# A change to a kernel

A Trainium2 kernel in raw Bass. Each change is traced through the code before it is run; then its result is given, and at the end why.

## The inputs

From the reference program:

~~~python
D_MODEL = 1024
BATCH = 1
SEQ = 256
DEPTH = 2
HEAD_DIM = 64
CONV_CH = 512
CONV_K = 3
FOX_HEADS = 8
FOX_WIDTH = FOX_HEADS * HEAD_DIM
EVEN_IN = 3 * CONV_CH + 3 * FOX_WIDTH + FOX_HEADS
Q_BLOCK = 128
NSA_GROUPS = 4
NSA_HPG = 4
NSA_HEADS = NSA_GROUPS * NSA_HPG
NSA_WIDTH = NSA_HEADS * HEAD_DIM
NSA_KV = NSA_GROUPS * HEAD_DIM
CMP_LEN = 32
CMP_STRIDE = 16
SLC_LEN = 64
SLC_TOPN = 16
WINDOW = 512
SLC_QCHUNK = 16
ODD_IN = NSA_WIDTH + 6 * NSA_KV + 3 * NSA_HEADS
REL_BUCKETS = 32
REL_MAX_DIST = 128
PEER_HEADS = 8
PEER_NKEYS = 128
PEER_EXPERTS = PEER_NKEYS * PEER_NKEYS
PEER_QDIM = 128
PEER_TOPK = 16
PEER_CHUNK = 128
N_EVEN = (DEPTH + 1) // 2
N_ODD = DEPTH // 2
EPS = 1e-6
NEG_INF = -1e30
FORCE_SCORE = 1e6
N_HEADS = D_MODEL // HEAD_DIM
SWA_Q_HEADS = N_HEADS // 2
SWA_KV_HEADS = max(1, SWA_Q_HEADS // 4)
MOBA_HEADS = N_HEADS - SWA_Q_HEADS
SWA_WIDTH = SWA_Q_HEADS * HEAD_DIM
SWA_KV_WIDTH = SWA_KV_HEADS * HEAD_DIM
MOBA_WIDTH = MOBA_HEADS * HEAD_DIM
def setup_inputs(seed=0):
    out = dict(first_inputs(seed))
    for name, value in second_inputs(seed + 1).items():
        if name != "x":
            out[name + "_2"] = value
    return out
def setup_inputs(seed=0):
    import zlib
    import numpy as np
    out = dict(_drawn_inputs(seed))
    spreads = {}
    factors = {'ada_b': 3.166,
     'even_q_g': 8.0,
     'even_k_g': 8.0,
     'odd_b_gate': 48.79,
     'odd_q_g': 8.0,
     'odd_k_g': 8.0,
     'odd_cmp_pos': 4.393,
     'ada_b_2': 2.764,
     'mix_b_in_2': 5.7,
     'attn_sinks_2': 4.736,
     'group_gain_2': 8.207,
     'rel_table': 4.234}
    for name, (base, spread) in spreads.items():
        noise = np.random.default_rng([zlib.crc32(name.encode()), seed]).standard_normal(out[name].shape)
        drawn = base * np.exp(spread * noise) if base else spread * noise
        out[name] = jnp.asarray(drawn.astype(out[name].dtype))
    for name, factor in factors.items():
        out[name] = (out[name] * factor).astype(out[name].dtype)
    return out
~~~

## The kernel

This version passes the check below. Parts that the changes do not touch are left out, as marked.

~~~python
import math
from contextlib import ExitStack
import numpy as np
import concourse.bass as bass
from concourse import mybir
F32 = mybir.dt.float32
F32R = mybir.dt.float32r
U32 = mybir.dt.uint32
ALU = mybir.AluOpType
ACT = mybir.ActivationFunctionType
AX = mybir.AxisListType
P = 128
S = 256
TT = S // P
D = 1024
KD = D // P
HD = 64
# ... lines 18 to 20 left out
FMAX = 3.0e38
# ... lines 22 to 29 left out
NCMP = 15
# ... lines 31 to 46 left out
NVEC = 30
# ... lines 48 to 74 left out
PHASES = ["mix0", "peer0", "mix1", "peer1", "ffn0", "hyb0", "ffn1", "ffn2", "hyb1", "ffn3"]
# ... lines 76 to 78 left out
def program(nc, xT, par, tab, vrow, cond, ada, stream, out):
    phases = PHASES
    start = {}
    units = 0
    for ph in phases:
# ... lines 84 to 89 left out
    split0, nsplit = {}, 0
    for ph in PHASES:
        split0[ph] = nsplit
# ... lines 93 to 95 left out
    for ph in PHASES:
# ... lines 97 to 101 left out
    for ph in PHASES[4:]:
        norm_no[ph] = k
        k += 2
    with ExitStack() as ctx:
# ... lines 106 to 111 left out
        def sem(name):
            return ctx.enter_context(nc.semaphore(name))
# ... lines 114 to 117 left out
        ps = [ctx.enter_context(nc.psum_tensor(f"ps{i}", [P, 512], F32)) for i in range(8)]
        x = sb("x", [P, KD, S])
        hT = sb("hT", [P, KD, S])
        ring = sb("ring", [P, SLOTS, UNIT])
        mods = sb("mods", [P, NVEC, KD])
        prm = sb("prm", [P, NPAR])
        stat = sb("stat", [P, 2, S])
        acol = sb("acol", [P, KD])
        small = sb("small", [P, 64])
        tok = sb("tok", [P, 48])
        arena = sb("arena", [P, NE, S])
# ... lines 129 to 141 left out
        ident, ones, bd, iota = pc("ident"), pc("ones"), pc("bd"), pc("iota")
        eps = small[:, 0:1]
        sq = cut(KD * S).rearrange("p (a b) -> p a b", a=KD)
# ... lines 145 to 238 left out
        xparts = over("norm_parts", "score", [P, 2, KD, S])
# ... lines 240 to 246 left out
        xt = x[:].rearrange("p a b -> p (a b)").rearrange("p (t d) -> p t d", t=TT)
        yt = gtmp[:].rearrange("p a b -> p (a b)").rearrange("p (t d) -> p t d", t=TT)
        hyb_yt = over("turned_outputs", "score", [P, TT, D], dt=F32)
        junk = sq.rearrange("p a b -> p (a b)").rearrange("p (q n) -> p q n", q=4)
# ... lines 251 to 253 left out
        x_sum, x_half, x_root, x_inv = tok[:, 10:14], tok[:, 14:16], tok[:, 16:18], tok[:, 18:20]
# ... lines 255 to 273 left out
        ada_read = sem("ada_read")
        x_ready = sem("x_ready")
# ... lines 276 to 278 left out
        mid_ready = sem("mid_ready")
        h_ready = sem("h_ready")
# ... lines 281 to 321 left out
        osq_ready = sem("osq_ready")
# ... lines 323 to 332 left out
        y_halved = sem("y_halved")
        y_rooted = sem("y_rooted")
        x_squared = sem("x_squared")
# ... lines 336 to 342 stand in the diff
        y_bank = sem("y_bank")
        pq_ready = sem("pq_ready")
        ps_ready = sem("ps_ready")
# ... lines 346 to 364 left out
        xlo_ready = sem("xlo_ready")
# ... lines 366 to 376 left out
        def late_phase(ph):
            return PHASES.index(ph) >= 4
# ... lines 379 to 388 left out
        def hx(kt):
            return ps[4 + kt // 2][:, kt % 2 * S:(kt % 2 + 1) * S]
# ... lines 391 to 437 left out
        def _(sp):
# ... lines 439 to 470 left out
            for tt in range(TT):
                sp.wait_ge(x_ready, KD * (len(phases) - 1) + 4 * (tt + 1))
                sp.dma_start(out[tt * P:(tt + 1) * P, :], xt[:, tt, :]).then_inc(out_done, 16)
            sp.wait_ge(out_done, 16 * TT)
        @block.tensor
        def _(pe):
            def products(out, unit, rhs, it=0, per=0, m=P, h_from=None, freed=None):
                w = slot_of(unit)
                wait_unit(pe, unit, it, per)
                for kt in range(KD):
                    if h_from is not None:
                        pe.wait_ge(h_ready, h_from + kt + 1)
# ... lines 483 to 486 left out
            def products_split(out, unit, n, xh, xl, it=0, per=0, x_from=None):
                hi, lo = (w.rearrange("p (k n) -> p k n", k=KD) for w in parts_of(unit, n))
                pe.wait_ge(wlo_ready, it * per + (n + 1))
                for kt in range(KD):
                    if x_from is not None and kt % 2 == 0:
                        pe.wait_ge(xlo_ready, x_from + kt // 2 + 1)
# ... lines 493 to 496 left out
            def products_first(banks, unit, n, x_from, h_from):
                parts = [[w.rearrange("p (k n) -> p k n", k=KD) for w in parts_of(unit + e, n + e)] for e in range(3)]
                pe.wait_ge(wlo_ready, n + 2)
                for kt in range(KD):
                    pe.wait_ge(h_ready, h_from + kt + 1)
# ... lines 502 to 511 left out
                for e, (out, (hi, lo)) in enumerate(zip(banks, parts)):
                    for kt in range(KD):
                        if e == 0:
                            pe.wait_ge(xlo_ready, x_from + kt + 1)
# ... lines 516 to 528 left out
            def busy(k, bank=ps[3]):
                for _ in range(k):
                    pe.matmul(bank[:, 0:P], ones, ones, start=True, stop=True)
            def sum_two(no, q):
                pe.wait_ge(sq_ready, 4 * no + q + 1)
                for kt in (2 * q, 2 * q + 1):
                    mm = pe.matmul(ps[0][:, 0:S], ones, sq[:, kt, :], start=(kt == 0), stop=(kt == KD - 1))
                if q == 3:
                    mm.then_inc(ss_ready, 1)
# ... lines 538 to 553 stand in the diff
                    toks = slice(tt * P, (tt + 1) * P)
                    for b in range(2):
                        cols = slice(b * 512, (b + 1) * 512)
# ... lines 557 to 563 left out
            def head_norm(c, bank=ps[3]):
                pe.wait_ge(hn_sq, c + 1)
                pe.wait_ge(hn_std, c + 1)
                pe.matmul(bank[:, 0:S], bd, hsq, start=True, stop=True).then_inc(hn_ss, 1)
            def scores(g, k, inst):
                pe.wait_ge(neg_ready, g + k + 1)
                h = slice(inst["half"] * HD, inst["half"] * HD + HD)
                bank = ps[4 + k % 2]
# ... lines 572 to 585 left out
            def turn(g, k, inst):
                bank, pr = ps[6 + k % 2], prob[:, k % 2]
# ... lines 588 to 643 left out
            def mix0(u):
# ... lines 645 to 706 left out
            def mix1(u):
# ... lines 708 to 721 left out
                def scores1(k):
                    inst, bank = mix1_insts[k], ps[4 + k % 3]
# ... lines 724 to 735 left out
                def turn1(k):
                    bank, pr = ps[4 + k % 3], prob3[k % 3]
# ... lines 738 to 861 left out
            def hyb(ph, l, u):
# ... lines 863 to 910 left out
                        for j in range(2):
                            out_row(j, (0,))
                    attend_pair(g, causal, ((o_read, r + 1),))
# ... lines 914 to 925 stand in the diff
                pe.wait_ge(wlo_ready, n + 19)
# ... lines 927 to 933 stand in the diff
                    pe.wait_ge(ffn_h, it * 4 + (NF * no + c + 1))
                    for w in range(2):
                        products_split(ps[2 * (c % 2) + w][:, 0:S], u + 2 * c + w, n + 2 * c + w,
                                       xparts[:, 0], xparts[:, 1], it, 8)
                pe.wait_ge(ffn_h, NF * no + 2)
                products_first([ps[w][:, 0:S] for w in range(3)], u, n, xlo0[ph], KD * norm_no_h[ph])
                products_split(ps[3][:, 0:S], u + 3, n + 3, xparts[:, 0], xparts[:, 1])
# ... lines 941 to 945 left out
                    pe.wait_ge(hlo_ready, NF * no + f + 1)
                    spread(u + f, n + f, f)
# ... lines 948 to 954 stand in the diff
                def query(hd):
                    products(ps[hd % 2][:, 0:S], u + hd, h, h_from=KD * norm_no_h[ph] if hd == 0 else None)
# ... lines 957 to 978 left out
                def expert_first(k):
# ... lines 980 to 987 left out
                    for kt in range(KD):
                        if kt % 2 == 0:
                            pe.wait_ge(xlo_ready, xlo0[ph] + kt // 2 + 1)
# ... lines 991 to 1032 left out
                if l:
                    for k in range(NE - 8, NE - 2):
                        if k == NE - 6:
                            pe.wait_ge(x_back, 16 * (l + 1))
                            for kt in range(KD):
                                for tt in range(TT):
                                    mm = pe.transpose(ps[2 * tt + kt // 4][:, kt % 4 * P:(kt % 4 + 1) * P],
                                                      x[:, kt, tt * P:(tt + 1) * P], ident)
                            mm.then_inc(x_turned, 1)
                        spread_t(u + k, n + k, a + k, 0, 0, False, False)
                    k = NE - 2
                    pe.wait_ge(wlo_ready, n + k + 2)
# ... lines 1045 to 1051 stand in the diff
                for b in range(2):
                    pe.wait_ge(y_act, b + 1)
                    pe.wait_ge(y_dve, b + 1)
                    for k in range(4 * b, 4 * b + 4):
                        for tt in range(TT):
                            c0 = (k % 2) * S + tt * P
                            mm = pe.transpose(ps[k // 2][:, c0:c0 + P], ysb[:, tt, k * P:(k + 1) * P], ident)
                        if k % 2:
                            mm.then_inc(y_turned, 1)
# ... lines 1061 to 1067 stand in the diff
                    busy(13, ps[4])
                if ph == "mix0":
                    pe.wait_ge(tab_ready, 1)
# ... lines 1071 to 1088 left out
        def _(act):
# ... lines 1090 to 1093 left out
            def have(func):
                act.drain()
                nc.scalar.activation(small[:, 30:31], eps, func)
            def norm_in(no, ph):
                i = phases.index(ph)
                have(ACT.Sqrt)
                for q in range(4):
                    if i:
                        act.wait_ge(x_ready, KD * (i - 1) + 2 * q + 2)
                    nc.scalar.activation(sq[:, 2 * q:2 * q + 2, :], x[:, 2 * q:2 * q + 2, :], ACT.Square).then_inc(sq_ready, 1)
                act.wait_ge(ss_ready, no + 1)
                nc.scalar.activation(stat[:, 0], ps[0][:, 0:S], ACT.Sqrt, bias=eps, scale=1.0 / D).then_inc(std_ready, 1)
                if ph.startswith("peer"):
                    have(ACT.Gelu_apprx_tanh)
            def shift(ph, vec):
# ... lines 1109 to 1133 stand in the diff
                def y_square(k):
                    if ph.startswith("hyb"):
                        act.wait_ge(y_mixed, 4 * int(ph[-1]) + k + 1)
# ... lines 1137 to 1143 left out
                    nc.scalar.activation(junk[:, k, :], y, ACT.Square, accum_out=y_sum[:, k:k + 1]).then_inc(y_squared, 1)
                def y_rooted_of(tt):
                    act.drain()
                    act.wait_ge(y_halved, TT * no + tt + 1)
                    nc.scalar.activation(y_root[:, tt:tt + 1], y_sum[:, 2 * tt + 1:2 * tt + 2], ACT.Sqrt,
                                         bias=y_half[:, tt:tt + 1], scale=1.0 / D).then_inc(y_rooted, 1)
                y_square(0)
# ... lines 1151 to 1166 stand in the diff
                    wait_used(act, unit_last - 3 + min(k, 1))
                    high(start[nxt] + k, split0[nxt] + k)
            def head_norm(c, bank, n=S, b=0, sums=ps[3]):
                nc.scalar.activation(hsq[:, 0:n], bank[:, 0:n], ACT.Square).then_inc(hn_sq, 1)
                act.wait_ge(hn_ss, c + 1)
                nc.scalar.activation(hstd[:, b, 0:n], sums[:, 0:n], ACT.Sqrt, bias=eps, scale=1.0 / HD).then_inc(hn_std, 1)
            def exps(g, k, inst):
# ... lines 1174 to 1176 left out
                for tt in range(TT):
                    cols = slice(tt * NCMP, (tt + 1) * NCMP) if n else (slice(0, P) if tt == 0 else slice(P, TW))
                    a = nc.scalar.activation(prob[:, b, cols], neg[:, b, cols], ACT.Exp, bias=negm[:, b, tt:tt + 1],
                                             scale=-1.0, accum_out=rows[:, b, tt:tt + 1])
# ... lines 1181 to 1199 left out
            def mix0(u):
# ... lines 1201 to 1209 left out
                nc.scalar.activation(ftmp[0:8, 3, :], ftmp[0:8, 2, :], ACT.Ln, bias=1.0).then_inc(logf_act, 1)
# ... lines 1211 to 1237 left out
            def mix1(u):
# ... lines 1239 to 1253 left out
                def exps1(k):
                    act.wait_ge(neg_ready, g + k + 3)
                    b = k % 3
                    for tt in range(TT):
                        cols = slice(tt * NCMP, (tt + 1) * NCMP) if mix1_insts[k]["kind"] == 0 else full_cols(tt)
                        a = nc.scalar.activation(prob3[b][:, cols], neg3[b][:, cols], ACT.Exp, bias=negm3[:, b, tt:tt + 1],
                                                 scale=-1.0, accum_out=rows3[:, b, tt:tt + 1])
# ... lines 1261 to 1268 left out
                def filled(j):
# ... lines 1270 to 1284 left out
                    elif j == 15:
                        act.wait_ge(hn_ss, hn + 9)
                        nc.scalar.activation(hstd[:, 0, 0:2 * NCMP], ps[3][:, 3 * P:3 * P + 2 * NCMP], ACT.Sqrt, bias=eps,
                                             scale=1.0 / HD).then_inc(hn_std, 1)
# ... lines 1289 to 1298 left out
                    elif j in (30, 31):
# ... lines 1300 to 1302 left out
                        nc.scalar.activation(hstd, ps[7 if p else 2][:].rearrange("p (a b) -> p a b", a=2), ACT.Sqrt, bias=eps,
                                             scale=1.0 / HD).then_inc(hn_std, 1)
# ... lines 1305 to 1313 left out
            def hyb(ph, l, u):
# ... lines 1315 to 1329 left out
                def gained(r):
                    chunk = r // 2 + 4 * (r % 2)
# ... lines 1332 to 1334 left out
                for i in range(4):
# ... lines 1336 to 1339 left out
                    nxt = b + 4 if i < 3 else b + 3
# ... lines 1341 to 1376 left out
            def ffn(ph, no, u):
# ... lines 1378 to 1406 left out
            def peer(ph, l, u):
# ... lines 1408 to 1433 left out
                def rows_hot(g, it=0, per=0):
# ... lines 1435 to 1438 left out
                    nc.scalar.activation(hot[:, g % 2, 2, :, :], hot_sq[:, g % 2, 2, :, :], ACT.Relu, bias=1.0,
                                         scale=-1.0).then_inc(hot2_ready, 1)
# ... lines 1441 to 1478 left out
                nc.scalar.activation(cond_late, cond_late, ACT.Silu).then_inc(c_ready, 1)
# ... lines 1480 to 1485 left out
                for k in range(NE - ends, NE - 2):
# ... lines 1487 to 1489 left out
                    if l and k >= NE - 6:
                        if k == NE - 6:
                            act.wait_ge(x_turned, 1)
                            have(ACT.Sqrt)
                        e = k - NE + 6
                        c = nc.scalar.copy(piece_of(xt, e), ps[e][:, :])
                        if e == 3:
                            c.then_inc(xt_ready, 1)
                if l:
# ... lines 1499 to 1512 stand in the diff
                    nc.scalar.copy(ysb[:, 0, b * 512:(b + 1) * 512], ps[4 + b][:]).then_inc(y_act, 1)
            act.wait_ge(setup_done, 1)
            act.wait_ge(c_in, 16)
# ... lines 1516 to 1528 stand in the diff
                elif ph == "mix1":
                    mix1(u)
                elif ph.startswith("peer"):
                    peer(ph, int(ph[-1]), u)
                elif ph.startswith("ffn"):
                    ffn(ph, int(ph[-1]), u)
# ... lines 1535 to 1540 left out
        def _(dve):
            V = nc.vector
            def low(unit, n, it=0, per=0):
                hi, lo = parts_of(unit, n)
                dve.wait_ge(whi_ready, it * per + (n + 1))
                V.tensor_tensor(out=lo, in0=raw_of(unit), in1=hi, op=ALU.subtract).then_inc(wlo_ready, 1)
            def norm_low(ph, xl, xh, freed=None):
                for q in range(4):
# ... lines 1549 to 1553 left out
                    V.tensor_tensor(out=xl[:, 2 * q:2 * q + 2, :], in0=hT[:, 2 * q:2 * q + 2, :],
                                    in1=xh[:, 2 * q:2 * q + 2, :], op=ALU.subtract).then_inc(xlo_ready, 1)
            def norm_in(ph, vec, gain):
# ... lines 1557 to 1561 left out
                for kt in range(KD):
                    V.scalar_tensor_tensor(out=hT[:, kt, :], in0=x[:, kt, :], scalar=acol[:, kt:kt + 1], in1=stat[:, 1],
                                           op0=ALU.mult, op1=ALU.mult).then_inc(mid_ready, 1)
            def gain_of(ph):
                vec = vec_of(ph)
                V.scalar_tensor_tensor(out=acol[:], in0=mods[:, vec + 1, :], scalar=1.0,
                                       in1=pc("pre", KD * ((norm_no[ph] - 4) // 2), KD), op0=ALU.add, op1=ALU.mult)
            def gate_columns(ph):
                hybrid = ph.startswith("hyb")
                V.scalar_tensor_tensor(out=gate_cols[:, int(hybrid)], in0=mods[:, vec_of(ph) + 2, :], scalar=1.0 if hybrid else 0.5,
                                       in1=pc("post", KD * ((norm_no[ph] - 4) // 2), KD), op0=ALU.mult,
                                       op1=ALU.mult).then_inc(gate_made, 1)
# ... lines 1574 to 1597 stand in the diff
                else:
                    wait_used(dve, start[ph] + phase_units(ph) - 1)
            def add_gated(ph):
                nxt = next_ffn(ph)
                for k in range(2):
                    low(start[nxt] + k, split0[nxt] + k)
# ... lines 1604 to 1606 left out
                def gated(k):
                    y_arrived(ph, k)
                    V.tensor_tensor(out=piece_of(yt, k), in0=ps[Y_BANK[k // 2][k % 2]][:, :],
                                    in1=row[:, k % 2 * 512:(k % 2 + 1) * 512], op=ALU.mult)
# ... lines 1611 to 1626 stand in the diff
                more = ph != phases[-1]
                row = row_of(ph)
                nxt = next_ffn(ph)
                gated = hyb_yt if hybrid else yt
                for k in range(2 if nxt else 0):
                    low(start[nxt] + k, split0[nxt] + k)
                dve.wait_ge(*row_arrived(ph))
                def mix(k):
# ... lines 1635 to 1637 left out
                    V.scalar_tensor_tensor(out=piece_of(yt, k), in0=ps[HYB_OUT[1][k // 2][k % 2]][:, :],
                                           scalar=o_inv[:, 2 + k // 2:3 + k // 2], in1=piece_of(yt, k),
                                           op0=ALU.mult, op1=ALU.add).then_inc(y_mixed, 1)
# ... lines 1641 to 1653 left out
                def add(k):
                    V.scalar_tensor_tensor(out=piece_of(xt, k), in0=piece_of(gated, k), scalar=y_inv[:, k // 2:k // 2 + 1],
                                           in1=piece_of(xt, k), op0=ALU.mult, op1=ALU.add).then_inc(x_ready, 2)
                if hybrid:
                    mix(0)
                    dve.drain()
                    gate(0)
                    mix(1)
# ... lines 1662 to 1668 stand in the diff
                    mix(3)
                    y_halved_of(1)
                    add(1)
                    gate(2)
                    dve.drain()
                    gate(3)
# ... lines 1675 to 1682 stand in the diff
                    y_halved_of(1)
# ... lines 1684 to 1698 stand in the diff
                return ps[bank + n // 2][:, (n % 2) * S:(n % 2 + 1) * S]
            def add_plain(ph, vec):
                turned = ph.startswith("peer")
# ... lines 1702 to 1705 left out
                for n in range(KD):
                    if turned:
                        dve.wait_ge(y_turned, 4 * int(ph[-1]) + n // 2 + 1)
                    V.scalar_tensor_tensor(out=x[:, n, :], in0=y_of(n, 0 if turned else 4), scalar=mods[:, vec + 2, n:n + 1], in1=x[:, n, :],
                                           op0=ALU.mult, op1=ALU.add).then_inc(x_ready, 1)
                dve.drain()
            def head_norm(c, out, bank, gcol, n=S, b=0):
# ... lines 1713 to 1716 left out
                V.scalar_tensor_tensor(out=out, in0=bank[:, 0:n], scalar=gcol, in1=hrec[:, 0:n],
                                       op0=ALU.mult, op1=ALU.mult).then_inc(hn_out, 1)
            def lowest(g, k, inst):
                wait_alone(dve, s_ready, g + k + 1)
                b = k % 2
                bank = ps[4 + b]
                first = inst.get("sink", FMAX)
                for tt in range(TT):
                    if inst["kind"] == "cmp":
                        cols = slice(tt * NCMP, (tt + 1) * NCMP)
                        o = (1 - tt) * P + CMP_LEN - 1
                        bias = nb[:, inst["nb"], inst["half"], o:o + 16 * (NCMP - 1) + 1:16]
                    else:
                        cols = slice(0, P) if tt == 0 else slice(P, TW)
                        if inst.get("row"):
                            bias = pc("cmask")[:, cols]
                        else:
                            bias = nb[:, inst["nb"], inst["half"], P:2 * P] if tt == 0 else nb[:, inst["nb"], inst["half"], 0:S]
# ... lines 1735 to 1754 left out
            def take_outputs(pairs, chunk, bank=2):
                dve.wait_ge(o_done, pairs)
                V.tensor_copy(oT[0:HD, chunk, :], ps[bank][0:HD, 0:S])
                V.tensor_copy(oT[HD:P, chunk, :], ps[bank + 1][HD:P, 0:S]).then_inc(o_read, 1)
            def ada_unit(c, k, n, cond_row):
# ... lines 1760 to 1766 left out
                V.tensor_tensor_reduce(out=w, in0=w, in1=cond_row, scale=1.0, scalar=0.0, op0=ALU.mult, op1=ALU.add,
                                       accum_out=vsum[:, c, k:k + 1]).then_inc(ada_used, 1)
            def ada_take(v, c):
                dve.drain()
                V.tensor_tensor(out=mods[:, v, :], in0=vsum[:, c, :],
                                in1=pc("adab").rearrange("p (v k) -> p v k", v=NVEC)[:, v, :], op=ALU.add).then_inc(ada_read, 1)
# ... lines 1773 to 1777 left out
            def mix0(u):
# ... lines 1779 to 1849 left out
            def mix1(u, vec):
# ... lines 1851 to 1867 left out
                def lowest1(k):
                    inst, bank, b = mix1_insts[k], ps[4 + k % 3], k % 3
# ... lines 1870 to 1876 left out
                    for tt in range(TT):
                        if inst["kind"] == 0:
                            cols, bias = slice(tt * NCMP, (tt + 1) * NCMP), nb_cmp[:, c, f, tt, :]
                        else:
                            cols, tile = full_cols(tt), nb4[c % 4]
                            bias = tile[:, f, P:2 * P] if tt == 0 else tile[:, f, 0:S]
# ... lines 1883 to 1906 left out
                V.tensor_scalar(g3[:, 0, :, 0], g3[:, 0, :, 0], pc("rowmask"), None, ALU.mult).then_inc(gate_ready, 1)
# ... lines 1908 to 1926 left out
                for n in range(KD):
                    add_piece(24 + n, ps[n]).then_inc(x_ready, 1)
                dve.drain()
            def hyb(ph, l, u):
                bcol = prm[:, COL["mixb"][0] + 13 * l:COL["mixb"][0] + 13 * l + 13]
                def project(out, bank, col, scale):
                    V.tensor_scalar(out, bank[:, 0:S], col, scale, ALU.add, ALU.mult).then_inc(q_ready, 1)
# ... lines 1934 to 1950 left out
                def gained_low(r):
                    chunk = r // 2 + 4 * (r % 2)
                    dve.wait_ge(og_ready, KD * l + r + 1)
                    V.scalar_tensor_tensor(out=og[:, 1, chunk, :], in0=oT[:, chunk, :], scalar=prm[:, g0 + chunk:g0 + chunk + 1],
                                           in1=og[:, 0, chunk, :], op0=ALU.mult, op1=ALU.subtract).then_inc(og_low, 1)
                for i in range(4):
# ... lines 1957 to 1971 left out
                    wait_used(dve, b + 1)
                    project(ks[:, 0], ps[0], b5[:, i, :], 1.0)
# ... lines 1974 to 1985 stand in the diff
                    take_outputs(r + 1, i + 4)
                gained_low(6)
                gained_low(7)
                u, n = u + 14, n + 11
                low(u + 3, n + 3)
                low(u + 4, n + 4)
                dve.wait_ge(og_std, l + 1)
                V.reciprocal(o_inv, o_root).then_inc(og_inv, 1)
# ... lines 1994 to 1996 left out
            def ffn(ph, no, u):
                n = split0[ph]
                m = ADA_FFN + 32 * no
                for f in range(NF):
# ... lines 2001 to 2012 left out
                    V.tensor_tensor(out=hid[:, e, :], in0=ps[2 * e + 1][:, 0:S], in1=sl[:, e, :],
                                    op=ALU.mult).then_inc(ffn_h, 1)
                    low(g + 4, k + 4)
                    dve.wait_ge(hhi_ready, NF * no + f + 1)
                    V.tensor_tensor(out=hparts[:, 1, f, :], in0=hid[:, e, :], in1=hparts[:, 0, f, :],
                                    op=ALU.subtract).then_inc(hlo_ready, 1)
# ... lines 2019 to 2031 left out
            def peer(ph, l, u):
# ... lines 2033 to 2049 left out
                def gates(tt):
# ... lines 2051 to 2056 left out
                    V.tensor_tensor(out=e3, in0=e3, in1=r_rec.unsqueeze(2).to_broadcast([P, PH, TOPK]),
                                    op=ALU.mult).then_inc(route_ready, 1)
# ... lines 2059 to 2186 left out
                def activations_low(j, k, it=0, per=0):
                    dve.wait_ge(ahi_ready, it * per + (k + 1))
                    V.tensor_tensor(out=alo[:, k % 2, :], in0=arena[:, j, :], in1=ahi[:, k % 2, :],
                                    op=ALU.subtract).then_inc(alo_ready, 1)
# ... lines 2191 to 2242 left out
            V.tensor_scalar(tabs[0:32, h0:h0 + 512], tabs[0:32, h0:h0 + 512], -1.0, None, ALU.mult).then_inc(tab_ready, 1)
            for k in range(KD):
                ada_unit(1, k, KD + k, cond_early)
                if k == 3:
                    dve.wait_ge(std_ready, 1)
                    V.reciprocal(stat[:, 1], stat[:, 0])
            ada_take(1, 1)
            dve.drain()
            for ph in phases:
# ... lines 2252 to 2258 stand in the diff
                    mix0(u)
                elif ph == "mix1":
                    mix1(u, vec)
                elif ph.startswith("peer"):
                    peer(ph, int(ph[-1]), u)
                elif ph.startswith("ffn"):
# ... lines 2265 to 2274 left out
        def _(pool):
            G = nc.gpsimd
            def low(unit, n):
                hi, lo = parts_of(unit, n)
                pool.wait_ge(whi_ready, n + 1)
                G.tensor_tensor(out=lo, in0=raw_of(unit), in1=hi, op=ALU.subtract).then_inc(wlo_ready, 1)
            def bias(e, f, head):
                pool.dma_start(nb[:, e, f, :], bias_tiles[head]).then_inc(bias_in[e], 16)
            def mix0():
# ... lines 2284 to 2291 left out
            def mix1():
                g = att0["mix1"]
                pool.wait_ge(x_ready, KD * phases.index("mix1"))
# ... lines 2295 to 2306 left out
                def blocks(a):
                    pool.wait_ge(kv_raw, 2 * a + 2)
                    for c in range(2):
                        src = kcv[:, 2 * a + c, :]
                        toks = bass.AP(src.tensor, src.offset, [list(src.ap[0]), [1, CMP_LEN], [16, NCMP]])
                        G.tensor_tensor(out=blk[:, a, :, c, :], in0=toks,
                                        in1=pc("pos", a * CMP_LEN, CMP_LEN).unsqueeze(2).to_broadcast([P, CMP_LEN, NCMP]),
                                        op=ALU.add).then_inc(blk_ready, 1)
# ... lines 2315 to 2321 left out
                    load(c)
                    keep(c)
            def hyb(ph, l):
# ... lines 2325 to 2335 stand in the diff
            def row_in(ph):
                pool.dma_start(row_of(ph), gate_home[row_no(ph):row_no(ph) + 1, :].to_broadcast([P, D])).then_inc(row_arrived(ph)[0], 16)
            def peer(ph, l):
                pool.wait_ge(x_ready, KD * phases.index(ph))
# ... lines 2340 to 2342 left out
                G.memset(arena[:, DIRECT:NE - 8, :], 1.0).then_inc(ones_ready, 1)
                wait_used(pool, start[ph] + PH + DIRECT - 1)
                G.memset(arena[:, NE - 8:NE, :], 1.0).then_inc(ones_ready, 1)
# ... lines 2346 to 2359 left out
                pool.dma_start(cond_late, cond[0:1, l * D:(l + 1) * D].to_broadcast([P, D])).then_inc(c_late_in, 16)
# ... lines 2361 to 2371 left out
            def ffn(ph, no):
                if no == 0:
                    pool.wait_ge(x_ready, KD * phases.index(ph))
                    pool.dma_start(cond_ffn, cond[0:1, D:2 * D].to_broadcast([P, D])).then_inc(c_late_in, 16)
# ... lines 2376 to 2412 left out
def vec_of(ph):
    return 3 * PHASES.index(ph)
norm_no_h = {ph: i for i, ph in enumerate(PHASES)}
# ... lines 2416 to 2437 left out
def weight_stream(a):
# ... lines 2439 to 2457 left out
    def ffn(l, n):
# ... lines 2459 to 2548 left out
~~~

## The check

Each version is built for the chip and then run in the instruction-level simulator with its race detector on. The run must end, and the outputs must be finite and agree with the reference within bounds. A version can fail by a data race, a semaphore race, a deadlock, NaN or inf, wrong values, a read of memory that it has not written, or a refusal by the build. The simulator fills memory that was never written with NaN and refuses most reads of bytes that still belong to an earlier tile. The race detector takes semaphore waits and drains, with what follows from them, as order. Queue order serves between TensorE's matmuls and transposes, except in the row-tile case below; on another engine it does not order a compute instruction's write after an earlier compute instruction's read, whatever the distance. It also counts as data races, when nothing orders them, two engines on one PSUM bank and 32-partition quadrant, reads included; two matmuls from different row tiles of one tiling mode into one bank and quadrant; and two Pool instructions in which different Q7 cores both read or both write the same 16 partitions, the cores being counted from each operand's start partition. A wait on an engine's compute instruction covers its earlier compute instructions. Most reads of SBUF or PSUM bytes last written under another tensor's name are refused, padding included.

## Change 1, to the kernel above

~~~diff
--- before.py
+++ after.py
@@ -336,7 +336,8 @@
         x_halved = sem("x_halved")
         x_rooted = sem("x_rooted")
         x_scaled = sem("x_scaled")
-        hx_ready = sem("hx_ready")
+        row_scaled = sem("row_scaled")
+        osq_added = sem("osq_added")
         x_turned = sem("x_turned")
         xt_ready = sem("xt_ready")
         h_free = sem("h_free")
@@ -538,16 +539,20 @@
             def sum_squares(no):
                 for q in range(4):
                     sum_two(no, q)
-            def turn_x(no, bank):
+            def turn_x(ph, bank):
+                i = PHASES.index(ph)
                 for tt in range(TT):
-                    pe.wait_ge(x_scaled, TT * no + tt + 1)
                     for kt in range(KD):
-                        mm = pe.matmul(hx(kt)[:, tt * P:(tt + 1) * P], xt[:, tt, kt * P:(kt + 1) * P], stat[:, tt, 0:P],
-                                       start=True, stop=True)
-                        if tt and kt % 2:
-                            mm.then_inc(hx_ready, 1)
-                    if tt == 0:
-                        busy(3, bank)
+                        if kt % 4 == 0:
+                            pe.wait_ge(x_ready, KD * (i - 1) + (4, 6, 6, 8)[2 * tt + kt // 4])
+                        if kt == 6 and tt == 0 and i == 4:
+                            pe.wait_ge(x_ready, KD * i)
+                        pe.transpose(hx(kt)[:, tt * P:(tt + 1) * P], xt[:, tt, kt * P:(kt + 1) * P], ident)
+                busy(6, bank)
+                for tt in range(TT):
+                    pe.wait_ge(x_scaled, TT * (i - 4) + tt + 1)
+                    pe.matmul(ps[3 - tt][:, 0:P], x_inv[:, tt:tt + 1].to_broadcast([P, P]), ident,
+                              start=True, stop=True).then_inc(row_scaled, 1)
             def finish(unit, n, banks, lhs):
                 parts = [parts_of(unit + e, n + e) for e in range(2)]
                 for tt in range(TT):
@@ -914,12 +919,11 @@
                 for j in range(2):
                     out_row(j, (1,))
                 out_row(2, range(TT))
-                pe.wait_ge(osq_ready, KD * (l + 1))
+                pe.wait_ge(osq_added, 6 * (l + 1))
                 for grp in range(2):
                     for tt in range(TT):
-                        for kt in range(4):
-                            mm = pe.matmul(ps[3][:, 2 * grp + tt:2 * grp + tt + 1], sq[:, 4 * grp + kt, tt * P:(tt + 1) * P],
-                                           ones[:, 0:1], start=(kt == 0), stop=(kt == 3))
+                        mm = pe.matmul(ps[3][:, 2 * grp + tt:2 * grp + tt + 1], sq[:, 4 * grp, tt * P:(tt + 1) * P],
+                                       ones[:, 0:1], start=True, stop=True)
                 mm.then_inc(og_sum, 1)
                 for j in range(3, 6):
                     out_row(j, range(TT))
@@ -927,7 +931,7 @@
                 pe.wait_ge(og_low, KD * (l + 1))
                 finish(u + 20, n + 17, HYB_OUT[1], lambda e, part, toks: og[:, part, 6 + e, toks])
                 pe.wait_ge(first_mixed, l + 1)
-                busy(12, ps[0])
+                busy(14, ps[0])
             def ffn(ph, no, u):
                 n = split0[ph]
                 def column(c, it):
@@ -948,7 +952,8 @@
                 pe.wait_ge(hlo_ready, NF * (no + 1))
                 pe.wait_ge(wlo_ready, n + NF)
                 finish(u + NF - 2, n + NF - 2, Y_BANK, lambda e, part, toks: hparts[:, part, NF - 2 + e, toks])
-                busy(12)
+                if ph != phases[-1]:
+                    busy(12, ps[1])
             def peer(ph, l, u):
                 h = lambda kt: hT[:, kt, :]
                 keys = pc("keys", l * NE, NE)
@@ -1045,7 +1050,7 @@
                     pe.wait_ge(alo_ready, a + k + 2)
                     finish(u + k, n + k, Y_BANK, lambda e, part, toks: (alo if part else ahi)[:, e, toks])
                     pe.wait_ge(xt_ready, 1)
-                    busy(8)
+                    busy(6, ps[1])
                     return
                 for k in range(NE - 4, NE):
                     spread_t(u + k, n + k, a + k, 0, 0, False, k == NE - 1)
@@ -1061,7 +1066,7 @@
             pe.wait_ge(params_in, 48)
             for ph in phases:
                 if late_phase(ph):
-                    turn_x(PHASES.index(ph) - 4, ps[0] if phases[phases.index(ph) - 1].startswith("hyb") else ps[3])
+                    turn_x(ph, ps[0] if phases[phases.index(ph) - 1].startswith("hyb") else ps[1])
                 elif ph != "peer1":
                     sum_squares(norm_no[ph])
                 if ph != "mix0" and not late_phase(ph):
@@ -1109,25 +1114,21 @@
                 n = norm_no_h[ph]
                 for kt in range(KD):
                     act.wait_ge(mid_ready, KD * n + kt + 1)
-                    nc.scalar.activation(hT[:, kt, :], hT[:, kt, :], ACT.Identity, bias=mods[:, vec, kt:kt + 1]).then_inc(h_ready, 1)
-            def turned_in(ph):
-                no = PHASES.index(ph) - 4
-                for kt in range(KD):
-                    act.wait_ge(hx_ready, 4 * no + kt // 2 + 1)
                     out = xparts[:, 0, kt, :] if ph.startswith("ffn") else hT[:, kt, :]
-                    nc.scalar.activation(out, hx(kt), ACT.Identity, bias=mods[:, vec_of(ph), kt:kt + 1],
-                                         scale=acol[:, kt:kt + 1]).then_inc(h_ready, 1)
-                if ph.startswith("ffn"):
-                    have(ACT.Silu)
+                    nc.scalar.activation(out, hT[:, kt, :], ACT.Identity, bias=mods[:, vec, kt:kt + 1]).then_inc(h_ready, 1)
             def x_square(ph, k):
                 act.wait_ge(x_ready, KD * PHASES.index(ph) + 2 * (k + 1))
                 nc.scalar.activation(junk[:, k, :], piece_of(xt, k), ACT.Square, accum_out=x_sum[:, k:k + 1]).then_inc(x_squared, 1)
-            def x_rooted_of(ph, tt):
-                no = PHASES.index(ph) - 3
+            def x_first_half(ph):
+                act.wait_ge(x_ready, KD * PHASES.index(ph) + 4)
+                nc.scalar.activation(junk[:, 0:2, :], xt[:, 0, :].rearrange("p (q n) -> p q n", q=2), ACT.Square,
+                                     accum_out=x_sum[:, 0:1])
                 act.drain()
-                act.wait_ge(x_halved, TT * no + tt + 1)
-                nc.scalar.activation(x_root[:, tt:tt + 1], x_sum[:, 2 * tt + 1:2 * tt + 2], ACT.Sqrt,
-                                     bias=x_half[:, tt:tt + 1], scale=1.0 / D).then_inc(x_rooted, 1)
+                nc.scalar.activation(x_root[:, 0:1], x_sum[:, 0:1], ACT.Sqrt, bias=eps, scale=1.0 / D).then_inc(x_rooted, 1)
+            def x_second_half(ph):
+                act.drain()
+                act.wait_ge(x_halved, PHASES.index(ph) - 2)
+                nc.scalar.activation(x_root[:, 1:2], x_sum[:, 3:4], ACT.Sqrt, bias=x_half[:, 1:2], scale=1.0 / D).then_inc(x_rooted, 1)
             def norm_out(ph, unit_last):
                 no = PHASES.index(ph) - 4
                 more = ph != phases[-1]
@@ -1151,16 +1152,13 @@
                 y_square(1)
                 y_rooted_of(0)
                 y_square(2)
-                if more:
-                    x_square(ph, 0)
                 y_square(3)
                 y_rooted_of(1)
                 if more:
-                    x_square(ph, 1)
-                    x_rooted_of(ph, 0)
+                    x_first_half(ph)
                     x_square(ph, 2)
                     x_square(ph, 3)
-                    x_rooted_of(ph, 1)
+                    x_second_half(ph)
             def next_high(ph, unit_last):
                 nxt = next_ffn(ph)
                 for k in range(3 if nxt else 0):
@@ -1499,14 +1497,12 @@
                     nxt = next_ffn(ph)
                     for k in range(2):
                         high(start[nxt] + k, split0[nxt] + k)
-                    x_square(ph, 0)
-                    x_square(ph, 1)
-                    x_rooted_of(ph, 0)
+                    x_first_half(ph)
                     x_square(ph, 2)
                     wait_used(act, u + NE - 2)
                     high(start[nxt] + 2, split0[nxt] + 2)
                     x_square(ph, 3)
-                    x_rooted_of(ph, 1)
+                    x_second_half(ph)
                     return
                 wait_used(act, u + NE - 1)
                 for b in range(2):
@@ -1516,13 +1512,13 @@
             nc.scalar.activation(cond_early, cond_early, ACT.Silu).then_inc(c_ready, 1)
             act.wait_ge(params_in, 48)
             for ph in phases:
-                if late_phase(ph):
-                    turned_in(ph)
-                else:
+                if not late_phase(ph):
                     norm_in(norm_no[ph], ph)
-                    if ph == "mix0":
-                        act.wait_ge(ada_read, 2)
-                    shift(ph, vec_of(ph))
+                if ph == "mix0":
+                    act.wait_ge(ada_read, 2)
+                shift(ph, vec_of(ph))
+                if ph.startswith("ffn"):
+                    have(ACT.Silu)
                 u = start[ph]
                 if ph == "mix0":
                     mix0(u)
@@ -1574,24 +1570,26 @@
             def halved(out, sums, semaphore, count, signal):
                 dve.wait_ge(semaphore, count)
                 V.tensor_scalar(out, sums, 1.0 / D, EPS, ALU.mult, ALU.add).then_inc(signal, 1)
-            def x_halved_of(ph, tt):
+            def x_halved_of(ph):
                 no = PHASES.index(ph) - 3
-                halved(x_half[:, tt:tt + 1], x_sum[:, 2 * tt:2 * tt + 1], x_squared, 4 * no + 2 * tt + 1, x_halved)
+                halved(x_half[:, 1:2], x_sum[:, 2:3], x_squared, 2 * no + 1, x_halved)
             def x_scaled_of(ph, tt):
                 no = PHASES.index(ph) - 3
                 dve.wait_ge(x_rooted, TT * no + tt + 1)
-                V.reciprocal(x_inv[:, tt:tt + 1], x_root[:, tt:tt + 1])
-                dve.drain()
-                V.tensor_scalar(stat[:, tt, 0:P], ident, x_inv[:, tt:tt + 1], None, ALU.mult).then_inc(x_scaled, 1)
+                V.reciprocal(x_inv[:, tt:tt + 1], x_root[:, tt:tt + 1]).then_inc(x_scaled, 1)
             def turned_in(ph):
                 vec = vec_of(ph)
-                for q in range(4):
-                    dve.wait_ge(h_ready, KD * norm_no_h[ph] + 2 * q + 2)
-                    for kt in (2 * q, 2 * q + 1):
-                        V.tensor_scalar(hT[:, kt, :], hx(kt), acol[:, kt:kt + 1], mods[:, vec, kt:kt + 1], ALU.mult, ALU.add)
-                    dve.drain()
-                    V.tensor_tensor(out=xparts[:, 1, 2 * q:2 * q + 2, :], in0=hT[:, 2 * q:2 * q + 2, :],
-                                    in1=xparts[:, 0, 2 * q:2 * q + 2, :], op=ALU.subtract).then_inc(xlo_ready, 2)
+                for tt in range(TT):
+                    dve.wait_ge(row_scaled, TT * (PHASES.index(ph) - 4) + tt + 1)
+                    V.tensor_copy(stat[:, 0, tt * P:(tt + 1) * P], ps[3 - tt][:, 0:P])
+                dve.drain()
+                for kt in range(KD):
+                    V.scalar_tensor_tensor(out=hT[:, kt, :], in0=hx(kt), scalar=acol[:, kt:kt + 1], in1=stat[:, 0, :],
+                                           op0=ALU.mult, op1=ALU.mult).then_inc(mid_ready, 1)
+                for kt in range(KD if ph.startswith("ffn") else 0):
+                    dve.wait_ge(h_ready, KD * norm_no_h[ph] + kt + 1)
+                    V.scalar_tensor_tensor(out=xparts[:, 1, kt, :], in0=hT[:, kt, :], scalar=mods[:, vec, kt:kt + 1],
+                                           in1=xparts[:, 0, kt, :], op0=ALU.add, op1=ALU.subtract).then_inc(xlo_ready, 1)
             def y_arrived(ph, k):
                 if k < 3:
                     dve.wait_ge(y_bank, 3 * row_no(ph) + k + 1)
@@ -1611,16 +1609,13 @@
                     dve.drain()
                 def add(k):
                     V.tensor_tensor(out=piece_of(xt, k), in0=piece_of(xt, k), in1=piece_of(yt, k), op=ALU.add).then_inc(x_ready, 2)
-                for k in range(3):
+                for k in range(4):
                     gated(k)
                     add(k)
-                x_halved_of(ph, 0)
-                gated(3)
                 x_scaled_of(ph, 0)
-                add(3)
-                x_halved_of(ph, 1)
+                x_halved_of(ph)
+                low(start[nxt] + 2, split0[nxt] + 2)
                 x_scaled_of(ph, 1)
-                low(start[nxt] + 2, split0[nxt] + 2)
             def add_normed(ph):
                 no = PHASES.index(ph) - 4
                 hybrid = ph.startswith("hyb")
@@ -1662,7 +1657,6 @@
                     y_halved_of(0)
                     dve.drain()
                     gate(1)
-                    low(start[nxt] + 2, split0[nxt] + 2)
                     mix(2)
                     y_scale(0)
                     add(0)
@@ -1675,8 +1669,6 @@
                 else:
                     y_halved_of(0)
                     gate(0)
-                    if nxt:
-                        low(start[nxt] + 2, split0[nxt] + 2)
                     gate(1)
                     y_scale(0)
                     add(0)
@@ -1684,15 +1676,14 @@
                     add(1)
                     gate(2)
                     gate(3)
-                if more:
-                    x_halved_of(ph, 0)
                 y_scale(1)
                 add(2)
+                add(3)
                 if more:
                     x_scaled_of(ph, 0)
-                add(3)
-                if more:
-                    x_halved_of(ph, 1)
+                    x_halved_of(ph)
+                    if nxt:
+                        low(start[nxt] + 2, split0[nxt] + 2)
                     x_scaled_of(ph, 1)
                 dve.drain()
             def y_of(n, bank=4):
@@ -1974,12 +1965,15 @@
                     if i < 3:
                         wait_used(dve, b + 2)
                         project(qs[:, 0], ps[1], b3[:, i + 1, :], -SCALE)
+                    if i == 3:
+                        low(b + 3, m + 3)
                     take_outputs(r, i)
                     dve.wait_ge(bias_in[1], i * 32 + 32 * (bias0[ph] + 1))
                     g = g + 2
                     for k in range(2):
                         lowest(g, k, causal[k])
-                    low(b + 4 if i < 3 else b + 3, m + 3)
+                    if i < 3:
+                        low(b + 4, m + 3)
                     for k in range(2):
                         normalize(g, k, causal[k])
                     low(b + 5 if i < 3 else b + 4, m + 4)
@@ -2252,7 +2246,7 @@
                 vec = vec_of(ph)
                 if not late_phase(ph):
                     norm_in(ph, vec, pc("norm", KD * norm_no[ph], KD))
-                elif ph.startswith("ffn"):
+                else:
                     turned_in(ph)
                 u = start[ph]
                 if ph == "mix0":
@@ -2325,11 +2319,19 @@
                 pool.wait_ge(x_ready, KD * phases.index(ph))
                 if l == 0:
                     pool.dma_start(vr[0:1, :, :, :], vrow).then_inc(vr_in, 16)
+                def add_squares(r):
+                    pool.wait_ge(osq_ready, KD * l + r + 1)
+                    first, chunk = 4 * (r % 2), r // 2 + 4 * (r % 2)
+                    G.tensor_tensor(out=sq[:, first, :], in0=sq[:, first, :], in1=sq[:, chunk, :], op=ALU.add).then_inc(osq_added, 1)
                 for i in range(4):
                     for e in range(2):
                         pool.wait_ge(o_read, i * 2 + (e + pair0[ph] - 1))
                         for f in range(2):
                             bias(e, f, i + (16 + 4 * f) if e == 0 else i * 2 + (24 + f))
+                    for r in (2 * i - 2, 2 * i - 1) if i >= 2 else ():
+                        add_squares(r)
+                add_squares(6)
+                add_squares(7)
             def row_out(ph, col):
                 row = gate_home[row_no(ph):row_no(ph) + 1, :]
                 pool.dma_start(row.rearrange("a (k p) -> p (a k)", p=P), col, allow_slow_non_contiguous=True).then_inc(row_home, 16)
~~~

### Trace

1. Hunks in order.
- `hx_ready` goes; `row_scaled` and `osq_added` are new.
- PE `turn_x`: transposes of `xt` into ps[4..7] behind `x_ready`; `busy(6)`; broadcast matmuls of `x_inv` into ps[3], ps[2].
- PE hyb: waits on `osq_added`, one matmul per ps[3] column; `busy(14, ps[0])`.
- PE ffn, peer1 and main loop: `busy` moves from ps[3] to ps[1].
- ACT: `shift` serves all phases; `x_first_half` and `x_second_half` use `junk[:, 0:2]` and `x_sum`.
- DVE: new `x_halved`/`x_squared` counts; `turned_in` reads ps[3], ps[2], `hx`, writes `stat[:, 0]`, `hT`, `xparts[:, 1]`; `low(+2)` moves later in `add_normed`; in hyb `low(b + 3)` moves earlier.
- Pool: `add_squares` sums `sq` chunks in place.

2. `x_ready` counts in `turn_x`. `add(k)` adds 2. The passing `x_square(ph, k)` waits `KD * index + 2 * (k + 1)`, so phase j raises the count from 8j to 8j+8. For ffn0 (i = 4) the base is 24 and the waits are 28, 30, 30, 32. `piece_of` is left out; the output DMA's `4 * (tt + 1)` makes pieces 0 and 1 token tile 0. Tile 0 needs 28; tile 1, kt 0–3 is piece 2 and needs 30; kt 4–7 needs 32. For ffn3 (i = 9) the waits are 68, 70, 70, 72. The `xt` reads are all ordered.

3. Do the transposes overwrite a bank that is still being read? `hx(kt)` is ps[4 + kt//2]. In peer1 `x_turned` fills ps[0..3] and ACT copies them out (`xt_ready`). `Y_BANK` and `HYB_OUT` are left out. In `add_gated`, DVE runs `gated(k)` before `add(k)`, so 28 covers banks of pieces 0 and 1, and 30 covers piece 2. The extra wait at kt == 6, `KD * i` = 32, covers `gated(3)` before ps[7] is written. In `add_normed` all `gate`, `mix` and `y_scale(1)` precede `add(2)`, and `y_scale(1)` follows ACT's `y_square(3)` by way of `y_rooted`; so base+6 covers every y read. Before that only kt 0–3 (ps[4], ps[5]) are written at base+4, which covers `add(1)` and tile 0's reads. Whether ps[4], ps[5] hold tile 0's outputs depends on the unprinted tables.

4. `x_squared` and `x_halved`. Increments now come from k = 2 and 3 only, 2 per phase, starting at peer1 (`no` = 0). `2 * no + 1` is 1 for peer1, 3 for ffn0, 11 for hyb1's successor count at `no` = 5; each is met by `x_square(ph, 2)`. `x_halved` rises once per phase: ACT waits `index - 2`, which is 1 at peer1 and 6 at hyb1. Correction: `no` = 5 is hyb1 itself (index 8), the last phase with `more`. `x_scaled` gives 1, 2 in peer1, and `turn_x` at i = 4 waits 1, 2. The counts agree.

5. A wait cycle from the moved `low`? In `add_gated`, `low(+2)` waits `whi_ready` from ACT's `high(+2)`, which comes after `x_square(ph, 2)` and before `x_second_half`. DVE issues `x_halved_of` before that `low`, so ACT's `x_halved` wait is met. In `add_normed` the place of `next_high` on ACT is left out; `low(+0)`, `low(+1)` open `add_normed` and need it already, and the passing `low(+2)` stood before `add(0)`, so `high(+2)` precedes the `x_square` calls. Moving the wait later makes no cycle.

6. `junk` on ACT. `x_first_half` writes `junk[:, 0:2, :]`, last written by `y_square(0)`, `(1)`; the `act.drain()` in `y_rooted_of` lies between. `x_square(ph, 2)`, `(3)` follow the drain in `x_first_half`. `x_sum[:, 0:1]` is drained before its Sqrt; `x_sum[:, 3:4]` by the drain in `x_second_half`. The rewrite of `x_root` follows the next phase's `x_ready`, which covers DVE's earlier reciprocal.

7. Broadcast matmul. `x_inv[:, tt]` broadcast as lhsT gives out[m, n] = x_inv[n], the token's factor on every partition, so `hx * acol * stat` matches the norm. The step-0 fp32 stationary operand: the Trainium skill does not say whether it is refused. It stays an open risk. Is ps[3] or ps[2] free? `x_scaled` comes from DVE after `add(3)`, through `x_rooted` after all ACT y reads. `busy` now targets ps[1] or ps[0], away from DVE's copies. Whether ps[1] is outside `Y_BANK` is unprinted; peer1's `busy(6, ps[1])` follows `pe.wait_ge(xt_ready, 1)`.

8. After the copies. DVE reads ps[3] on `row_scaled` 1 while PE writes ps[2], a different bank. The `row_scaled` wait covers the earlier transposes. In ffn, `products_first` writes ps[0..2] after `h_ready`, which follows `mid_ready` and the `dve.drain()` behind the copies. In hyb the first `products` takes `h_from` on unprinted lines; the passing code needed `h_ready` there for `hT`.

9. `hT` in `turned_in`. DVE writes `hT[:, kt]` and increments `mid_ready`; each phase now adds 8, so `KD * n + kt + 1` is 33..40 for ffn0. ACT reads, writes `xparts[:, 0]` or `hT`, and raises `h_ready`; DVE's second loop waits on it and adds 8 × 1 to `xlo_ready`, as 4 × 2 did. The low part is (hT + shift) − high, as before. `acol` is now read on DVE; the call of `gain_of` is unprinted, and `add_normed` ends with `dve.drain()`, while the new drain in `turned_in` precedes the read in every case.

10. Pool `add_squares`. `osq_ready` rises per r, with chunk `r // 2 + 4 * (r % 2)`. r = 2: `sq[:, 0] += sq[:, 1]`; r = 3: `sq[:, 4] += sq[:, 5]`; both at i = 2. At i = 3, r = 4: `sq[:, 0] += sq[:, 2]`, r = 5. Then r = 6, 7: six increments, matching `6 * (l + 1)`. Is r = 4's read and write of `sq[:, 0]` ordered after r = 2's write? Between them stand `pool.wait_ge(o_read, ...)`, DMAs and `pool.wait_ge(osq_ready, KD * l + 5)`. `o_read` comes from DVE, `osq_ready` from the squaring engine. No engine but PE waits on `osq_added`, and PE waits only for all six. Pool has no drain. So nothing chains r = 2's completion to r = 4.

11. Does queue order close it? Each partition is served by the same Q7 core in both instructions. The Trainium skill, "GPSIMD Engine Reference", states that a core begins the next instruction after finishing its share, and warns that consecutive Pool instructions are no barrier; it does not state that the writes have landed. Among compute instructions the check grants queue order to TensorE only, and off TensorE it does not order a write after an earlier read: r = 2 reads `sq[:, 0]`, r = 4 writes it. The same holds for 3→5, 4→6, 5→7, with only `osq_ready` waits between 5, 6 and 7.

12. hyb `low(b + 3)` at i = 3 now precedes `take_outputs`; it needs ACT's `high`, which is unprinted, so a cycle cannot be shown.

13. Weighing. The counts and PSUM orders close on printed lines or rest on unprinted tables. The unordered in-place chain on `sq[:, 0]` and `sq[:, 4]` holds on every schedule and is met in hyb0. A refusal of the broadcast lhsT would come earlier but is only possible. The forecast is a data race on `sq` in Pool's `add_squares`.

Verdict before the run: it fails with a data race (chance of passing: 22 in 100).

### Result

The version failed with a data race.

~~~text
RaceCondition: Single-core race (core 0)
READ(arena) without proper synchronization with prior op WRITE(arena) which is Pool instruction #602, but this READ is only synchronized with Pool instructions through #499.
Prior Instruction I-19044 :  PL TensorTensor wait:S[osq_ready]>=3 out=[dt.float32@arena_set:[[32768, 128], [1, 256]]] in=[dt.float32@arena_set:[[32768, 128], [1, 256]], dt.float32@arena_set+256:[[32768, 128], [1, 256]]] op=AluOpType.add  update:S[osq_added]++1
Current Instruction I-19054 :  PL TensorTensor wait:S[osq_ready]>=5 out=[dt.float32@arena_set:[[32768, 128], [1, 256]]] in=[dt.float32@arena_set:[[32768, 128], [1, 256]], dt.float32@arena_set+512:[[32768, 128], [1, 256]]] op=AluOpType.add  update:S[osq_added]++1
~~~

## Trying a fix

Steps 10 and 11 found it. Pool #602 (`osq_ready` >= 3) is r = 2 writing `sq[:, 0]`; I-19054 (`osq_ready` >= 5) is r = 4 reading it, synchronized only through #499. Pool's own `osq_added` must be awaited inside the helper, for both chains, r = 4 to 7.

~~~diff
--- before.py
+++ after.py
@@ -2322,4 +2322,6 @@
                 def add_squares(r):
                     pool.wait_ge(osq_ready, KD * l + r + 1)
+                    if r > 3:
+                        pool.wait_ge(osq_added, 6 * l + r - 2)
                     first, chunk = 4 * (r % 2), r // 2 + 4 * (r % 2)
                     G.tensor_tensor(out=sq[:, first, :], in0=sq[:, first, :], in1=sq[:, chunk, :], op=ALU.add).then_inc(osq_added, 1)
~~~

At r = 4 to 7 the waits are 6l + 2 to 6l + 5, exactly the adds already issued, so each accumulator write has completed before it is read again. All counted increments are earlier on Pool, so no cycle arises, and PE still waits for six. What remains is the rest of hyb0 and the later phases, where the left-out bank tables or the earlier `low(b + 3)` could still show a fault. A pass is more likely. Chance of passing: 80 in 100.

The patched version passed the check.

The run confirms that the `osq_added` waits end the report; the patch was not run on a chip. It cures the fault with slightly more order than needed: r = 4 needs `6 * l + 1` and r = 5 `6 * l + 2`, one less than the patch waits for, and likewise at r = 6 and 7. Overlap between the two chains is given up.

## Why change 1 failed

The deciding rule is the check's: order comes from waits and drains, with what follows from them, and among compute instructions queue order serves only between TensorE's matmuls and transposes, except in the row-tile case. Before the change no Pool sum existed: PE added the chunks in `ps[3]` with four matmuls per column, behind `osq_ready`.

Harm on a chip is unsettled. All operands start at partition 0 over 128 partitions, so each core rereads its own partitions, whereas the Trainium skill, "GPSIMD Engine Reference", reports stale reads for partitions that a different core wrote.

The trace in hindsight. The forecast was right, and step 10 decided it.

Step 4's "11 for hyb1's successor count" is false: 11 = 2 × 5 + 1 belongs to hyb1 itself (index 8), as the step then corrects. Step 6's "last written by `y_square(0)`, `(1)`" describes the call in `norm_out`; it does not hold for the call of `x_first_half` in `peer1`, which no `y_square` precedes.

Steps 2, 3, 5, 7, 8, 9 and 12 rested on left-out lines (`piece_of`, `Y_BANK`, `HYB_OUT`, the places of `next_high`, `gain_of` and `high`, hyb's `h_from`). The patched version keeps all those lines and passed, so in the simulator they hold: the broadcast lhsT builds, `busy` on ps[1] raises no conflict, and the moved `low` calls make no cycle.

To carry over. When a change adds an in-place accumulation over several instructions of an engine other than TensorE, check for each pair on the same destination that the later one is ordered after the earlier one has completed: by a drain, by a wait on the semaphore of the earlier add or of a later compute instruction of that engine, or by what follows from waits on other engines. A wait on the new input's producer does not order the earlier add unless that producer itself came after it in such a chain.
